# A change to a kernel

A Trainium2 kernel in raw Bass. Each change is traced through the code before it is run; then its result is given, and at the end why.

## The inputs

From the reference program:

~~~python
D_MODEL = 1024
BATCH = 1
SEQ = 256
DEPTH = 1
N_MEM = 256
MIX_WIDTH = D_MODEL
ML_HEADS = 4
ML_WIDTH = MIX_WIDTH // 2
ML_HEAD_DIM = ML_WIDTH // ML_HEADS
ML_CHUNK = 64
ML_CONV = 4
SWA_HEAD_DIM = 64
SWA_WIDTH = MIX_WIDTH - ML_WIDTH
SWA_HEADS = SWA_WIDTH // SWA_HEAD_DIM
SWA_KV_HEADS = SWA_HEADS // 4
SWA_GROUP = SWA_HEADS // SWA_KV_HEADS
SWA_KV_WIDTH = SWA_KV_HEADS * SWA_HEAD_DIM
WINDOW = 128
BLOCK = 128
REL_BUCKETS = 32
REL_MAX_DIST = 128
XA_HEADS = 4
XA_HEAD_DIM = D_MODEL // XA_HEADS
D_FF = 256 * ((8 * D_MODEL // 3 + 255) // 256)
FFN_CONV = 3
ALPHA = (2.0 * DEPTH) ** 0.25
BETA = (8.0 * DEPTH) ** -0.25
EPS = 1e-5
IN_SPLITS = (2 * ML_WIDTH, 3 * ML_WIDTH, 4 * ML_WIDTH, 4 * ML_WIDTH + ML_HEADS, 4 * ML_WIDTH + 2 * ML_HEADS, 4 * ML_WIDTH + 2 * ML_HEADS + SWA_WIDTH, 4 * ML_WIDTH + 2 * ML_HEADS + SWA_WIDTH + SWA_KV_WIDTH)
N_IN = IN_SPLITS[-1] + SWA_KV_WIDTH
f32 = jnp.float32
SC_WIDTH = D_MODEL // 4
SC_GROUPS = 4
SC_KERNEL = 3
def setup_inputs(seed=0):
    out = dict(first_inputs(seed))
    for name, value in second_inputs(seed + 1).items():
        if name != "x":
            out[name + "_2"] = value
    return out
def setup_inputs(seed=0):
    import zlib
    import numpy as np
    out = dict(_drawn_inputs(seed))
    spreads = {}
    factors = {'ml_conv_b': 8.0,
     'ml_i_bias': 42.468,
     'ml_norm_g': 4.99,
     'swa_sinks': 8.0,
     'ffn_conv_b': 5.156,
     'ssm_conv_b_2': 8.0,
     'ssm_d_2': 4.127,
     'ssm_norm_w_2': 5.217}
    for name, (base, spread) in spreads.items():
        noise = np.random.default_rng([zlib.crc32(name.encode()), seed]).standard_normal(out[name].shape)
        drawn = base * np.exp(spread * noise) if base else spread * noise
        out[name] = __import__('jax').numpy.asarray(drawn.astype(out[name].dtype))
    for name, factor in factors.items():
        out[name] = (out[name] * factor).astype(out[name].dtype)
    return out
~~~

## The kernel

This version passes the check below. Parts that the changes do not touch are left out, as marked.

~~~python
from contextlib import ExitStack
import numpy as np
import concourse.bass as bass
from concourse import mybir
F32 = mybir.dt.float32
F32R = mybir.dt.float32r
ALU = mybir.AluOpType
ACT = mybir.ActivationFunctionType
AX = mybir.AxisListType.X
T = 256
ALPHA = 2.0 ** 0.25
LN_EPS = 1e-5
RMS_EPS = 1e-6
# ... lines 14 to 18 left out
VEC = {}
# ... lines 20 to 31 left out
CON = {"ident": 0, "mneg": 128, "mstrict": 256, "tri": 384, "ones": 512, "o128": 640, "o256": 768,
       "o1024": 896}
NC_ = 897
class Queue:
    def __init__(self, sem):
        self.sem, self.n, self.todo, self.seen = sem, 0, [], {}
    def wait(self, *tokens):
        need = {}
        for t in tokens:
            if t is not None:
                k = id(t[0])
                if t[1] > self.seen.get(k, 0) and t[1] > need.get(k, (None, 0))[1]:
                    need[k] = t
        for k, (sem, v) in need.items():
            self.seen[k] = v
            self.todo.append(lambda e, s=sem, v=v: e.wait_ge(s, v))
    def do(self, fn, *tokens, inc=True):
        self.wait(*tokens)
# ... lines 50 to 53 left out
        self.todo.append(lambda e: fn(e).then_inc(self.sem, 1))
        return (self.sem, self.n)
    def now(self):
        return (self.sem, self.n)
class Bank:
    def __init__(self, ap):
        self.ap, self.free, self.held = ap, [], False
class Banks:
    def __init__(self, banks):
        self.banks, self.i = banks, 0
    def get(self):
        while True:
            b = self.banks[self.i % len(self.banks)]
            self.i += 1
            if not b.held:
                return b
def build(nc, A, out):
    with ExitStack() as ctx:
        def sb(name, cols, dt=F32):
# ... lines 73 to 75 left out
        PE, AC, DV, SP, GP = (Queue(sem(n)) for n in ("s_pe", "s_act", "s_dve", "s_sp", "s_pool"))
        con = sb("con", NC_)
# ... lines 78 to 81 left out
        X = sb("X", 2048)[:, :].rearrange("p (k t) -> p k t", t=T)
        INH = sb("INH", 2048, F32R)[:, :].rearrange("p (k t) -> p k t", t=T)
        INL = sb("INL", 2048, F32R)[:, :].rearrange("p (k t) -> p k t", t=T)
        HIH = sb("HIH", 22 * T, F32R)[:, :].rearrange("p (k t) -> p k t", t=T)
        HIL = sb("HIL", 22 * T, F32R)[:, :].rearrange("p (k t) -> p k t", t=T)
        SQ = sb("SQ", 1024)[:, :].rearrange("p (a n) -> p a n", a=2)
# ... lines 88 to 90 left out
        SMALL = sb("small", 448)
        CB = sb("cb", 1024)
        bk = [Bank(ctx.enter_context(nc.psum_tensor(f"ps{i}", [128, 512], F32))[:, :]) for i in range(8)]
        lin, att = Banks(bk[0:3]), Banks(bk[3:8])
        ROWS = [SQ[:, i // 2, (i % 2) * T:(i % 2 + 1) * T] for i in range(4)] + [st[:, i, :] for i in range(3)]
# ... lines 96 to 103 left out
        def C(name, n=128, p=128):
            return con[0:p, CON[name]:CON[name] + n]
        def V(name, i=0, n=1, p=128):
            return vec[0:p, VEC[name] + i:VEC[name] + i + n]
        def act(o, i, f, *w, **kw):
            return AC.do(lambda e: e.activation(o, i, f, **kw), *w)
        def tt(o, a, b, op, *w):
            return DV.do(lambda e: e.tensor_tensor(o, a, b, op), *w)
        def ts(o, a, s1, s2, op0, op1, *w):
            if op1 is None:
                return DV.do(lambda e: e.tensor_scalar(o, a, s1, None, op0), *w)
            return DV.do(lambda e: e.tensor_scalar(o, a, s1, s2, op0, op1), *w)
        def stt(o, a, s, b, op0, op1, *w):
            return DV.do(lambda e: e.scalar_tensor_tensor(out=o, in0=a, scalar=s, in1=b, op0=op0, op1=op1), *w)
        def copy(o, i, *w):
            return DV.do(lambda e: e.tensor_copy(o, i), *w)
        def recip(o, i, *w):
            return DV.do(lambda e: e.reciprocal(o, i), *w)
        def rstd(o, v, eps, *w):
            t = ts(o, v, eps, None, ALU.add, None, *w)
            return t, recip(o, o, act(o, o, ACT.Sqrt, t))
        def mm(o, l, r, *w, start=True, stop=True, inc=False):
            return PE.do(lambda e: e.matmul(o, l, r, start=start, stop=stop, skip_group_check=True), *w, inc=inc)
        def tr(o, i, ident, *w, inc=False):
            return PE.do(lambda e: e.transpose(o, i, ident), *w, inc=inc)
        nsem = [0]
        def dma(o, i, *w, s=None, q=None):
# ... lines 131 to 134 left out
            q.wait(*w)
            q.todo.append(lambda e: e.dma_start(o, i).then_inc(s, 16))
# ... lines 137 to 150 left out
        def add(key, w, c0, kt, mod=0, spread=False):
# ... lines 152 to 237 left out
        used = [0]
# ... lines 239 to 243 left out
        def load():
# ... lines 245 to 247 left out
            if plan[i][3] is None:
                rval[s] += 16
                dma(raw[:, s * 1024:(s + 1) * 1024], plan[i][1], *rfree[s], s=rsem[s])
            for ps, ks, cs, src in plan[i][1] if plan[i][3] is not None else ():
                rval[s] += 16
                dma(rawv(s)[ps, ks, cs], src, *rfree[s], s=rsem[s])
# ... lines 254 to 257 left out
        t_vec = dma(vec[:, :], A["vecs"])
        t_con = dma(con[:, :], A["consts"])
        t_cb = dma(CB[:, :], bass.AP(tensor=A["c"].tensor, offset=0, ap=[[0, 128], [1, 1024]]))
        MOD = SMALL[:, 168:424]
        GM = MOD[:, 72:104]
        t_sc = None
        hooks = []
        def mod_step(g, w, t):
# ... lines 266 to 275 stand in the diff
            i = staged[0]
            if i >= len(plan):
                return
            while loaded[0] <= min(i, len(plan) - 1):
                load()
            staged[0] += 1
            key, _, n, kind = plan[i]
            s, t = where[i]
            if kind is None:
                rfree[s] = [mod_step(key[1], raw[:, s * 1024:(s + 1) * 1024], t)]
                return
            src = rawv(s)[:, 0:n, :]
            if kind:
                h = nhl[0] % NHL
                nhl[0] += 1
                hi, lo, fr = hlv(hir, h)[:, 0:n, :], hlv(lor, h)[:, 0:n, :], hfree[h]
                assert fr is not None, "its last reader is not issued yet"
                hfree[h] = None
            else:
                h = None
                hi, lo, fr = HIH[:, key[1]:key[1] + n, :], HIL[:, key[1]:key[1] + n, :], []
            if kind == "pairs":
                for j in range(2):
                    sv = src.rearrange("p k (g j d) -> p k g j d", g=2, j=2)[:, :, :, j, :]
                    hv, lv = (x[:, :, 128 * j:128 * j + 128].rearrange("p k (g d) -> p k g d", g=2) for x in (hi, lo))
                    a = act(hv, sv, ACT.Copy, t, *fr)
                    b = tt(lv, sv, hv.bitcast(F32), ALU.subtract, t, a, *fr)
            else:
                a = act(hi, src, ACT.Copy, t, *fr)
                b = tt(lo, src, hi.bitcast(F32), ALU.subtract, t, a, *fr)
            rfree[s] = [a, b]
            where[i] = (h, a, b)
        def take(key, k0):
            while plan[used[0]][3] is None:
                used[0] += 1
            i = used[0]
            assert plan[i][0] == (key, k0), (plan[i][0], key, k0)
            used[0] += 1
            while staged[0] <= i:
                stage()
            n = sum(1 for p in plan[i + 1:staged[0]] if p[3] is not None)
            while n < AHEAD and staged[0] < len(plan) and (not plan[staged[0]][3] or hfree[nhl[0] % NHL] is not None):
                n += plan[staged[0]][3] is not None
# ... lines 319 to 324 left out
        class Inp:
            def __init__(self, hi, lo):
                self.hi, self.lo, self.tok, self.free = hi, lo, {}, []
            def put(self, k, n, src, *w):
                a = act(self.hi[:, k:k + n, :], src, ACT.Copy, *w, *self.free)
                b = tt(self.lo[:, k:k + n, :], src, self.hi[:, k:k + n, :].bitcast(F32), ALU.subtract,
                       a, *w, *self.free)
                for j in range(k, k + n):
                    self.tok[j] = (a, b)
                return b
        def three(o, lh, ll, rh, rl, start, stop):
            mm(o, lh, rh, start=start, stop=False)
            mm(o, lh, rl, start=False, stop=False)
            return PE.do(lambda e: e.matmul(o, ll, rh, start=False, stop=stop, skip_group_check=True), inc=stop)
# ... lines 339 to 346 left out
        def linears_g(keys, kt, x, outs=None):
            bs = [lin.get() for _ in keys]
            default = lambda p: [(p[:, 0:256], "f", lambda w, k: w[:, k, 0:128]),
                                 (p[:, 256:512], "f", lambda w, k: w[:, k, 128:256])]
            oo = [(outs or default)(b.ap) for b in bs]
            first = [True] * len(keys)
            done = [None] * len(keys)
            for b in bs:
# ... lines 355 to 365 stand in the diff
                            if kind == "f":
                                cv = rest[0]
                                done[c] = three(o, cv(hi, k), cv(lo, k), x.hi[:, kk, :], x.lo[:, kk, :], first[c], last)
                            else:
                                tk = slice(rest[0] * 128, rest[0] * 128 + 128)
                                cv = rest[1]
                                done[c] = three(o, x.hi[:, kk, tk], x.lo[:, kk, tk], cv(hi, k), cv(lo, k), first[c], last)
                            first[c] = False
                        if k == n - 1:
                            if not last:
                                fn = PE.todo.pop()
                                hfree[h] = [PE.do(fn)]
                            else:
                                hfree[h] = [done[c]]
                if k0 + HALF < kt:
                    yield
            return list(zip(bs, done))
# ... lines 383 to 387 left out
        def wide2(ap):
            return ap.rearrange("p (b t) -> p b t", t=T)
        xin = Inp(INH, INL)
        for t, (k, n) in zip(t_xs, ((0, 2), (2, 2), (4, 4))):
            xin.put(k, n, X[:, k:k + n, :], t)
            if k == 0:
                stage()
        def split(name, *w):
            src, hi, lo = vec[:, VEC[name]:VEC[name] + 64], HIH[:, 20, 0:64], HIL[:, 20, 0:64]
            a = act(hi, src, ACT.Copy, t_vec, *w)
            b = tt(lo, src, hi.bitcast(F32), ALU.subtract, a, *w)
            return (*(v.rearrange("p (k c) -> p k c", c=8) for v in (hi, lo)), (a, b))
        def conv2(o, ps, K, wname, bname, nb, i, *w):
            wv = lambda j, b: V(wname, j * nb + i + b)
            t = [None, None]
            for b in range(2):
                p = ps[:, b * T:(b + 1) * T]
                t[b] = act(o[:, b, :], p, ACT.Identity, *w, scale=wv(K - 1, b), bias=V(bname, i + b))
# ... lines 406 to 418 left out
        SQT = fat(4)
        SKV = fat(2)
# ... lines 421 to 424 left out
        def bias_table():
# ... lines 426 to 436 left out
            ts_ = []
            for h in range(8):
                src = bass.AP(tensor=sv.tensor, offset=h * 128 * 384 + 127, ap=[[383, 128], [1, 256]])
# ... lines 440 to 447 left out
        for c in range(4):
# ... lines 449 to 456 left out
            if c == 1:
                g = lin.get()
                PE.wait(*g.free, *tw)
# ... lines 460 to 474 left out
                Mx, FM = ab, fg
                t10 = DV.do(lambda e: e.tensor_tensor_scan(Mx, U, U, 0.0, ALU.max, ALU.max), t9)
                t_fm = tt(FM, Fc, Mx, ALU.add, t10)
# ... lines 478 to 488 left out
        def projections():
            def o_gate(c):
                b, t = yield from linear_g(("o", c), 8, xin)
                got["o", c] = act(OG[:, 2 * c:2 * c + 2, :], wide2(b.ap), ACT.Sigmoid, t)
# ... lines 493 to 499 left out
            got["skv"] = copy(SKV.rearrange("p a t -> p (a t)"), b.ap, t)
            b.free = [got["skv"]]
            yield
            for c in range(2):
                b, t = yield from linear_g(("sq", c), 8, xin)
                got["sq"] = copy(SQT[:, 2 * c:2 * c + 2, :], wide2(b.ap), t)
# ... lines 506 to 512 left out
            for c in range(4):
                b, t = yield from linear_g(("kv", c), 8, mem)
                b.free = [act(KC[:, 2 * c:2 * c + 2, :], wide2(b.ap), ACT.Copy, t)]
                t_kc.append(b.free[0])
                yield
            for c in range(4):
                b, t = yield from linear_g(("kv", 4 + c), 8, mem, lambda p: [
                    (p[:, 256 * m:256 * m + 256], "t", m, lambda w, k: w[:, k, :]) for m in range(2)])
                b.free = [act(VC[:, :, 256 * c:256 * c + 256], wide2(b.ap), ACT.Copy, t)]
                t_kc.append(b.free[0])
                yield
        at[0] = tmp0
        def ml_arena():
            return fa(3).rearrange("p (h n) -> p h n", h=2), fat(2), fat(2)
        ml_arenas = [ml_arena() for _ in range(2)]
        b = att.get()
# ... lines 529 to 560 stand in the diff
                t = mm(b0.ap[:, h * T:(h + 1) * T], QK[:, 4 + h0 + h, 0:128], QK[:, h0 + h, :], inc=h == 1)
            PE.wait(*b1.free)
            for h in range(2):
                tb = mm(b1.ap[:, h * 128:(h + 1) * 128], QK[:, 4 + h0 + h, 128:256], QK[:, h0 + h, 128:256], inc=h == 1)
            t = stt(AR[:, :, 0:256], wide2(b0.ap), 128 ** -0.5, AR[:, :, 0:256], ALU.mult, ALU.mult, t, tw)
            b0.free = [t]
            tS = stt(AR[:, :, 256:384], b1.ap[:, 0:256].rearrange("p (h n) -> p h n", h=2), 128 ** -0.5,
                     AR[:, :, 256:384], ALU.mult, ALU.mult, tb)
            b1.free = [tS]
# ... lines 570 to 602 stand in the diff
            yield 1
        def swa(gg, at0, fr, bo):
            at[0] = at0
            LG = fa(6).rearrange("p (j n) -> p j n", j=4)
            PT = fa(6).rearrange("p (x j q) -> p x j q", x=3, j=4)
            SM = SMALL[:, 8 + 80 * gg:40 + 80 * gg]
            mx, nm, rs, es = (SM[:, 8 * i:8 * i + 8].rearrange("p (n j) -> p n j", n=2) for i in range(4))
            P = slice(64 * gg, 64 * gg + 64)
            b0 = att.get()
            PE.wait(*b0.free, got["sq"], got["skv"])
            for j in range(4):
                t0 = mm(b0.ap[:, j * 128:(j + 1) * 128], SQT[P, j, 0:128], SKV[P, 0, 0:128], inc=j == 3)
            tl = stt(LG[:, :, 0:128], b0.ap.rearrange("p (j n) -> p j n", j=4), 0.125, BI[:, 4 * gg:4 * gg + 4, 128:256],
                     ALU.mult, ALU.add, t0, *t_bi, *fr)
            b0.free = [tl]
            for jj in range(2):
                b1 = att.get()
                PE.wait(*b1.free)
                for j in range(2):
                    t1_ = mm(b1.ap[:, j * 256:(j + 1) * 256], SQT[P, 2 * jj + j, 128:256], SKV[P, 0, 0:256], inc=j == 1)
                tl = stt(LG[:, 2 * jj:2 * jj + 2, 128:384], wide2(b1.ap), 0.125, BI[:, 4 * gg + 2 * jj:4 * gg + 2 * jj + 2, :],
# ... lines 624 to 631 left out
            tn_ = ts(nm, mx, -1.0, None, ALU.mult, None, ta_)
            for n in range(2):
                te = tt(es[:, n, :], sk, nm[:, n, :], ALU.add, tn_)
            for n in range(2):
                for j in range(4):
                    v = LG[:, j, 0:128] if n == 0 else LG[:, j, 128:384]
                    tx = act(v, v, ACT.Exp, tn_, te, bias=nm[:, n, j:j + 1], accum_out=rs[:, n, j:j + 1])
                if n == 0:
                    yield 1
            te = act(es, es, ACT.Exp)
# ... lines 642 to 649 left out
            for x in range(3):
                bt = att.get()
                PE.wait(*bt.free, tpr)
# ... lines 653 to 657 left out
            PE.wait(tpt, *bo[0].free, *bo[1].free)
# ... lines 659 to 662 left out
        def swa_end(bo):
            for n in range(2):
                tq = copy(SQT[:, :, n * 128:(n + 1) * 128], bo[n].ap.rearrange("p (j q) -> p j q", j=4), got["att", 0], got["att", 1])
# ... lines 666 to 678 left out
        fr = [PE.now(), DV.now(), AC.now()]
# ... lines 680 to 687 left out
        def resid(c, b, t, alpha=ALPHA):
            xc = X[:, 2 * c:2 * c + 2, :]
            t = stt(xc, xc, alpha, wide2(b.ap), ALU.mult, ALU.add, t, t_x)
# ... lines 691 to 696 left out
        DG = st[:, 2:4, :].rearrange("p a (m n) -> p a m n", m=2)
        SN = SMALL[:, 424:436]
        o1024 = con[:, CON["o1024"]:CON["o1024"] + 1]
        def preload(fn):
            act(SN[0:1, 11:12], con[0:1, CON["ones"]:CON["ones"] + 1], fn, t_con)
        def part(a, q, i, *w):
            b, n = stb["b"].ap, stb["n"]
            for which, v in ((0, a), (1, q)):
                if v is None:
                    continue
                PE.wait(w[which])
                for m in range(2):
                    col = (2 * which + m) * n + i
                    t = mm(b[:, col:col + 1], v[:, m * 128:(m + 1) * 128], o1024, inc=m == 1)
            return t
        def open_stats(n):
            stb["b"], stb["n"] = att.get(), n
            PE.wait(t_con, *stb["b"].free)
        def stats(c, src, t, mean):
            sq = SQ[:, int(c > 0), :].rearrange("p (b t) -> p b t", t=T)
            q = act(sq, src, ACT.Square, t, *sqf[int(c > 0)])
            if c == 0:
                stb["q"], stb["m"] = q, t
                return q
            if c < 3:
                stb["q"] = tt(SQ[:, 0, :], SQ[:, 0, :], SQ[:, 1, :], ALU.add, q, stb["q"])
                sqf[1] = [stb["q"]]
                if mean:
                    prev = X[:, 0:2, :] if c == 1 else XS_SUM
                    stb["m"] = tt(XS_SUM, prev, src, ALU.add, t, stb["m"], *sumf[0])
                if c == 2:
                    tq = tt(SQ[:, 0, 0:T], SQ[:, 0, 0:T], SQ[:, 0, T:2 * T], ALU.add, stb["q"])
                    tm = tt(st[:, 0, :], st[:, 0, :], st[:, 1, :], ALU.add, stb["m"]) if mean else None
# ... lines 730 to 736 stand in the diff
            tq = tt(SQ[:, 1, 0:T], SQ[:, 1, 0:T], SQ[:, 1, T:2 * T], ALU.add, q)
            t = part(st[:, 1, :] if mean else None, SQ[:, 1, 0:T], 1, tm, tq)
            sqf[1] = [t]
            sumf[0] = [t]
            return t
        def spread(v, i):
            dg = DG[:, i, :, :]
            t = tt(dg, C("ident").unsqueeze(1).to_broadcast([128, 2, 128]), v.unsqueeze(2).to_broadcast([128, 2, 128]),
                   ALU.mult, DV.now(), t_con, *dgf[i])
            b = att.get()
            t = mm(b.ap[:, 0:T], C("ones"), dg.rearrange("p m n -> p (m n)"), t, *b.free, inc=True)
# ... lines 748 to 750 left out
        def finish(mean, eps, t):
            b, n = stb["b"], stb["n"]
            bm = None
# ... lines 754 to 757 left out
            if mean:
                a = tt(SN[:, 8:10], SN[:, 0:2], SN[:, 0:2], ALU.mult, a)
                a = stt(SN[:, 2:4], SN[:, 2:4], eps, SN[:, 8:10], ALU.add, ALU.subtract, a)
                a = ts(SN[:, 2:4], SN[:, 2:4], eps, None, ALU.max, None, a)
            else:
                a = ts(SN[:, 2:4], SN[:, 2:4], eps, None, ALU.add, None, a)
            q = act(SN[:, 4:6], SN[:, 2:4], ACT.Sqrt, a)
            if mean:
                bm = spread(SN[:, 0:2], 0)
            recip(SN[:, 6:8], SN[:, 4:6], q)
            return bm, spread(SN[:, 6:8], 1)
# ... lines 769 to 783 stand in the diff
                    inp.tok[k + i] = (h, x)
                if dfree is not None:
                    dfree[k // 2 % 2] = [x]
                return x
            for k, n in UNITS:
                d = dst(k, n)
                a = src(k, n)
                fr = dfree[k // 2 % 2] if dfree is not None else []
                if bm is not None:
                    t = tt(d, a, over(bm[0].ap[:, 0:T], n), ALU.subtract, bm[1], *w, *fr)
# ... lines 794 to 800 stand in the diff
                        h = act(inp.hi[:, k + i, :], d[:, i, :], ACT.Identity, t, t_vec, *inp.free,
                                scale=gcol(k + i), bias=bcol(k + i))
                else:
                    h = square(k, n, d, t)
                if inp is None:
# ... lines 806 to 816 stand in the diff
            return apply(bm, br, xs, xs, lambda k: V(gn, k), lambda k: V(bn, k), inp, square=square)
        for c in range(4):
            b, t = linear(("wout", c), 8, mix)
            t = resid(c, b, t)
            t = stats(c, X[:, 2 * c:2 * c + 2, :], t, True)
        x1 = Inp(INH, INL)
        x1.free = [PE.now()]
# ... lines 824 to 828 left out
        SX = SMALL[:, 40:168]
        ph = [PE.now(), DV.now(), AC.now()]
        tqc = []
        two = linears([("xq", 0), ("xq", 1)], 8, x1)
        for c in range(4):
            b, t = two[c] if c < 2 else linear(("xq", c), 8, x1)
            tqc.append(copy(QC[:, 2 * c:2 * c + 2, :], wide2(b.ap), t, *ph))
            b.free = [tqc[-1]]
        oc = Inp(INH, INL)
        oc.free = [PE.now()]
        OCF = fat(8)
        def xattn():
# ... lines 841 to 844 left out
            for i in range(6):
                if i < 4:
                    h = i
                    b = att.get()
                    PE.wait(*b.free, tqc[h], *t_kc)
                    for n in range(2):
                        for d in range(2):
                            t = mm(b.ap[:, n * T:(n + 1) * T], QC[:, 2 * h + d, n * 128:(n + 1) * 128], KC[:, 2 * h + d, :],
                                   start=d == 0, stop=d == 1, inc=(n == 1 and d == 1))
                    mxx, nmx, rsx = (SX[:, 32 * h + 2 * k:32 * h + 2 * k + 2] for k in range(3))
                    t = DV.do(lambda e, b=b, mxx=mxx: e.tensor_reduce(mxx, wide2(b.ap), AX, ALU.max), t, *ph)
                    t = ts(nmx, mxx, -0.0625, None, ALU.mult, None, t)
                    for n in range(2):
                        te = act(PX[:, h % 2, n, :], b.ap[:, n * T:(n + 1) * T], ACT.Exp, t, *pf[h % 2], *ph, scale=0.0625,
                                 bias=nmx[:, n:n + 1], accum_out=rsx[:, n:n + 1])
# ... lines 860 to 864 left out
                if 1 <= i < 5:
                    h = i - 1
                    b = att.get()
                    PE.wait(*b.free, lg[h])
# ... lines 869 to 875 left out
                if i >= 2:
                    h = i - 2
                    b = att.get()
                    PE.wait(*b.free, pr[h])
# ... lines 880 to 895 left out
        x2.free = [PE.now()]
# ... lines 897 to 903 left out
        hid.free = [PE.now()]
# ... lines 905 to 908 left out
        def hid_put(c, t):
            gfree[c % NG] = [hid.put(2 * c, 2, GA[c % NG], t)]
# ... lines 911 to 923 left out
        for c in range(4):
            b, t = linear(("down", c), 22, hid)
            t = resid(c, b, t)
            t = stats(c, X[:, 2 * c:2 * c + 2, :], t, True)
        sqp = {}
        def square3(k, n, d, t):
            b = k // 2 % 2
            s_ = SQ[:, b, (k % 2) * T:(k % 2 + n) * T].rearrange("p (b t) -> p b t", t=T)
            for i in range(n):
                h = act(s_[:, i, :], d[:, i, :], ACT.Square, t, *sqf[b], scale=V("ln3_g", k + i), bias=V("ln3_b", k + i))
# ... lines 934 to 940 left out
        t_x3 = layer_norm("ln3_g", "ln3_b", None, t, square3)
        at[0] = 0
        ph = [PE.now(), DV.now(), AC.now()]
        def mod_bias(a, b):
            return tt(MOD[:, a:b], MOD[:, a:b], V("mod_b", a, b - a), ALU.add, DV.now())
        t_gm = stt(GM[:, 0:8], MOD[:, 8:16], 1.0, V("g_pre_mix", n=8), ALU.add, ALU.mult, mod_bias(0, 16))
        HB = fat(4)
        hb_free = [[], []]
# ... lines 949 to 955 stand in the diff
        at[0] = base2 = 0
        Z = fat(4)
        Q2, K2 = fat(2), fat(2)
        V2 = fa(2).rearrange("p (m c) -> p m c", m=2)
        XS = fat(4)
        BCT = fat(2)
# ... lines 962 to 965 left out
        def ev(name, dst, func=None, got=None):
            b, t = got or linear((name, 2), 8, h1)
            if func is not None:
                t = act(dst, wide2(b.ap), func, t)
            else:
                t = copy(dst, wide2(b.ap), t)
            b.free = [t]
            return t
        wh, wl, tw = split("w_dt", PE.now())
# ... lines 975 to 977 left out
        bdt = lin.get()
        PE.wait(*bdt.free, *tw)
        for k in range(8):
            tdt = three(bdt.ap[0:8, 0:T], wh[:, k, :], wl[:, k, :], h1.hi[:, k, :], h1.lo[:, k, :], k == 0, k == 7)
        b, t = linear(("v", 2), 8, h1, lambda p: [
            (p[:, 256 * m:256 * m + 256], "t", m, lambda w, k: w[:, k, :]) for m in range(2)])
        t_v2 = copy(V2, wide2(b.ap), t)
        b.free = [t_v2]
        dt, aa, ee, uu, ac, nac, one = (v[0:8, :] for v in ROWS)
        t = ts(dt, bdt.ap[0:8, 0:T], V("dtb", p=8), None, ALU.add, None, tdt)
        bdt.free = [t]
        t = act(aa, dt, ACT.Abs, t)
        t = act(ee, aa, ACT.Exp, t, scale=-1.0)
        ta = ts(uu, ee, 1.0, None, ALU.add, None, t)
        tl = act(aa, uu, ACT.Ln, ta)
        tb = stt(ee, uu, -1.0, ee, ALU.add, ALU.subtract, ta)
        tb2 = recip(uu, uu, tb, tl)
        tb3 = tt(ee, ee, uu, ALU.mult, tb2)
        t = tt(aa, aa, ee, ALU.subtract, tb3, tl)
        t = stt(dt, dt, 0.0, aa, ALU.max, ALU.add, t)
        t_dt = t
        an = ROWS[3][0:8, 0:1]
        tA = act(an, V("alog", p=8), ACT.Exp, tb3, t_dt)
        t = ts(aa, dt, an, -1.0, ALU.mult, ALU.mult, tA, t_dt)
        to = DV.do(lambda e: e.memset(one, 1.0))
        t_ac = DV.do(lambda e: e.tensor_tensor_scan(ac, one, aa, 0.0, ALU.mult, ALU.add), t, to)
        t_nac = ts(nac, ac, -1.0, None, ALU.mult, None, t_ac)
        t_xs = []
        silu = None
        for i, (n, dst) in enumerate((("xs0", XS[:, 0:2, :]), ("xs1", XS[:, 2:4, :]), ("bc", BCT))):
            b, t = linear((n, 2), 8, h1)
            tc = conv2(dst, b.ap, 4, "ssm_conv_w", "ssm_conv_b", 6, 2 * i, t)
            b.free = tc
            if silu:
                t_xs.append(silu())
            silu = lambda dst=dst, tc=tc: act(dst, dst, ACT.Silu, *tc)
            if i == 1:
                DC = MOD[:, 128:160].rearrange("p (x m h) -> p x m h", x=2, m=2)
                b = att.get()
                PE.wait(*b.free, t_nac, t_dt)
                for x, src in enumerate((dt, nac)):
                    for m in range(2):
                        t = tr(b.ap[:, 16 * x + 8 * m:16 * x + 8 * m + 8], src[:, m * 128:(m + 1) * 128], con[0:8, 0:8], inc=(x == 1 and m == 1))
                t_dc = copy(MOD[:, 128:160], b.ap[:, 0:32], t)
# ... lines 1022 to 1026 left out
        t = copy(SCC, wide2(b.ap), t)
        b.free = [t]
        t_xs.append(silu())
        b, t2_ = linear(("scx", 2), 8, h1)
        t = tt(SCC, SCC, wide2(b.ap), ALU.mult, t, t2_)
        b.free = [t]
# ... lines 1033 to 1041 left out
        b.free = [t]
# ... lines 1043 to 1046 left out
        GLS = fat(16)
        t_gl = {}
        t_br = {}
        def gates():
            def gate(c):
                b, t = yield from linear_g(("gl", c), 8, h1)
                dst = GLS[:, 2 * c:2 * c + 2, :] if c < 8 else GLC[:, 2 * c - 16:2 * c - 14, :]
                t_gl[c] = act(dst, wide2(b.ap), ACT.Sigmoid, t, *ph)
                b.free = [t_gl[c]]
                yield
            def branch(key, c, x, g):
                b, t = yield from linear_g((key, c), 2, x)
                dst = GLS[:, 2 * g:2 * g + 2, :]
                t_br[g] = tt(dst, dst, wide2(b.ap), ALU.mult, t, t_gl[g])
# ... lines 1061 to 1077 left out
        GLC = fat(8)
        def sbreak():
            fr = []
            ms = C("mstrict").unsqueeze(1).to_broadcast([128, 2, 128])
            for hp in range(2):
                b0 = [att.get(), att.get()]
                for h in range(2):
                    P = slice(64 * h, 64 * h + 64)
                    PE.wait(*b0[h].free, t_q2, t_k2)
                    mm(b0[h].ap[:, 0:256], K2[P, hp, 0:128], Q2[P, hp, :])
                    t = mm(b0[h].ap[:, 256:384], K2[P, hp, 128:256], Q2[P, hp, 128:256], inc=True)
                    tz = ts(ZT[:, h, :], b0[h].ap[:, 0:384], 0.125, None, ALU.mult, None, t, *fr)
# ... lines 1090 to 1102 stand in the diff
                mm(r3, C("tri"), LM[:, :, 0:256], start=True, stop=False)
                t = mm(r3[:, :, 128:256], C("ones"), LM[:, :, 256:384], start=False, stop=True, inc=True)
                s3 = bs.ap[:, 0:256].rearrange("p (h n) -> p h n", h=2)
                t2_ = mm(s3, C("tri"), LM[:, :, 256:384], *bs.free, inc=True)
                t = tt(ZT[:, :, 0:256], ZT[:, :, 0:256], r3, ALU.add, t, tz)
                br.free = [t]
                t = tt(ZT[:, :, 256:384], ZT[:, :, 256:384], s3, ALU.add, t2_)
                bs.free = [t]
                t = act(ZT, ZT, ACT.Exp, t)
# ... lines 1112 to 1114 left out
                bo = att.get()
                PE.wait(*bo.free, t, t_v2)
                for h in range(2):
                    P = slice(64 * h, 64 * h + 64)
                    cs = slice(hp * 128 + 64 * h, hp * 128 + 64 * h + 64)
                    mm(bo.ap[P, 0:256], V2[:, 0, cs], ZT[:, h, 0:256], start=True, stop=False)
                    t = mm(bo.ap[P, 128:256], V2[:, 1, cs], ZT[:, h, 256:384], start=False, stop=True, inc=h == 1)
                t = copy(Q2[:, hp, :], bo.ap[:, 0:256], t)
                bo.free = [t]
                yb.put(hp, 1, Q2[:, hp:hp + 1, :], t)
                fr = [t]
                yield 1
        def ssm():
            ARs = FA[:, sc_at * 256:(sc_at + 3) * 256].rearrange("p (h n) -> p h n", h=2)
            CBS = fa(2)[:, 0:384]
            for m in range(2):
                b = att.get()
                PE.wait(*b.free, *t_xs)
                for k in range(4):
                    t = tr(b.ap[:, k * 128:(k + 1) * 128], XS[:, k, m * 128:(m + 1) * 128], C("ident"), inc=k == 3)
                t_xd = tt(XD[:, m, :].rearrange("p (h d) -> p h d", h=8), b.ap.rearrange("p (h d) -> p h d", h=8),
                          MOD[:, 128 + 8 * m:136 + 8 * m].unsqueeze(2).to_broadcast([128, 8, 64]), ALU.mult, t, t_dc)
                b.free = [t_xd]
            yield 1
            fr = [t_ya]
            fc = []
            mn = C("mneg").unsqueeze(1).to_broadcast([128, 2, 128])
            for gi in range(2):
                P = slice(64 * gi, 64 * gi + 64)
                b = att.get()
                PE.wait(*b.free)
# ... lines 1146 to 1149 left out
                for hp in range(2):
                    h0 = 4 * gi + 2 * hp
                    b = att.get()
                    PE.wait(*b.free, t_ac)
# ... lines 1154 to 1160 left out
                    for h in range(2):
                        act(ARs[:, h, 0:256], ARs[:, h, 0:256], ACT.Exp, t, t_dc, bias=MOD[:, 144 + h0 + h:145 + h0 + h])
                        te = act(ARs[:, h, 256:384], ARs[:, h, 256:384], ACT.Exp, bias=MOD[:, 152 + h0 + h:153 + h0 + h])
                    t = tt(ARs, ARs, CBS.unsqueeze(1).to_broadcast([128, 2, 384]), ALU.mult, te, t_cb)
                    yield 2
                    bo = att.get()
                    PE.wait(*bo.free, t, t_xd)
                    for h in range(2):
                        P2_ = slice(64 * h, 64 * h + 64)
                        cs = slice((h0 + h) * 64, (h0 + h) * 64 + 64)
                        mm(bo.ap[P2_, 0:256], XD[:, 0, cs], ARs[:, h, 0:256], start=True, stop=False)
                        to_ = mm(bo.ap[P2_, 128:256], XD[:, 1, cs], ARs[:, h, 256:384], start=False, stop=True, inc=h == 1)
                    fr = [to_]
                    kb = h0 // 2
                    t = stt(XS[:, kb, :], XS[:, kb, :], V("ssm_d", kb), bo.ap[:, 0:256], ALU.mult, ALU.add, to_)
# ... lines 1176 to 1179 left out
                y2 = XS[:, 2 * gi:2 * gi + 2, :]
                tq = act(Z[:, 2 * gi:2 * gi + 2, :], y2, ACT.Square, t)
                yield 2
                b = att.get()
                PE.wait(*b.free, tq)
                for k in range(2):
                    t = mm(b.ap[:, 0:256], C("o256"), Z[:, 2 * gi + k, :], start=k == 0, stop=k == 1, inc=k == 1)
                t0, t = rstd(Z[:, 2 * gi, :], b.ap[:, 0:256], RMS_EPS, t)
                b.free = [t0]
                for k in range(2):
                    t2_ = stt(XS[:, 2 * gi + k, :], XS[:, 2 * gi + k, :], V("ssm_norm_w", 2 * gi + k), Z[:, 2 * gi, :],
                              ALU.mult, ALU.mult, t)
                yc.put(2 * gi, 2, y2, t2_)
# ... lines 1193 to 1196 left out
            pass
        at[0] = tmp3
        mg = Inp(HIH[:, 8:16, :], HIL[:, 8:16, :])
        for c in range(4):
            SGC = GLC[:, 2 * c:2 * c + 2, :]
            b, t = linear(("yc", c), 4, yc)
# ... lines 1203 to 1228 stand in the diff
                    h = act(s_, X[:, 2 * c:2 * c + 2, :], ACT.Square, a2, *sqf[c % 2])
                    if c == 0:
                        open_stats(8)
                    for i in range(2):
                        sqp["t"] = part(None, s_[:, i, :], 2 * c + i, None, h)
                    sqf[c % 2] = [sqp["t"]]
                if last:
                    outs[-1] = dma(out.rearrange("(k p) t -> p k t", p=128)[:, 2 * c:2 * c + 2, :], X[:, 2 * c:2 * c + 2, :], a2)
            return outs
        t_md = mod_bias(16, 40)
        stt(GM[:, 8:16], MOD[:, 32:40], 1.0, V("g_pre_ffn", n=8), ALU.add, ALU.mult, t_md)
        t_gm = tt(GM[:, 16:24], MOD[:, 16:24], V("g_post_mix", n=8), ALU.mult, t_md)
        o = post("wo", 8, mg, 16, mof, False)
        h2 = Inp(INH, INL)
# ... lines 1243 to 1249 stand in the diff
        gfree = [[DV.now(), AC.now()] for _ in range(NG)]
        hd = Inp(HIH, HIL)
        hd.free = [PE.now()]
        two = linears([("fi", 0), ("fi", 11)], 8, h2)
        for c in range(11):
            s = c % NG
            b, t = linear(("fi", c), 8, h2) if c else two[0]
            tg = act(GT[s], wide2(b.ap), ACT.Silu, t, *gfree[s])
            b.free = [tg]
            if c:
                gfree[(c - 1) % NG] = [hd.put(2 * c - 2, 2, GT[(c - 1) % NG], tm_)]
            b, t = linear(("fi", 11 + c), 8, h2) if c else two[1]
            tm_ = tt(GT[s], GT[s], wide2(b.ap), ALU.mult, t, tg)
            b.free = [tm_]
        hd.put(20, 2, GT[10 % NG], tm_)
        mof = [DV.now(), AC.now()]
        t_gm = tt(GM[:, 24:32], MOD[:, 40:48], V("g_post_ffn", n=8), ALU.mult, mod_bias(40, 48))
        o = post("fo", 22, hd, 24, mof, True)
        SP.wait(*o)
        assert used[0] == len(plan)
# ... lines 1270 to 1283 left out
        def _(e):
            for f in AC.todo:
# ... lines 1286 to 1313 left out
def _vecs(a):
    v = np.zeros((128, NV), np.float32)
    def cols(name, x):
# ... lines 1317 to 1356 left out
~~~

## The check

Each version is built for the chip and then run in the instruction-level simulator with its race detector on. The run must end, and the outputs must be finite and agree with the reference within bounds. A version can fail by a data race, a semaphore race, a deadlock, NaN or inf, wrong values, a read of memory that it has not written, or a refusal by the build. The simulator fills memory that was never written with NaN and refuses most reads of bytes that still belong to an earlier tile. The race detector takes semaphore waits and drains, with what follows from them, as order. Queue order serves between TensorE's matmuls and transposes, except in the row-tile case below; on another engine it does not order a compute instruction's write after an earlier compute instruction's read, whatever the distance. It also counts as data races, when nothing orders them, two engines on one PSUM bank and 32-partition quadrant, reads included; two matmuls from different row tiles of one tiling mode into one bank and quadrant; and two Pool instructions in which different Q7 cores both read or both write the same 16 partitions, the cores being counted from each operand's start partition. A wait on an engine's compute instruction covers its earlier compute instructions. Most reads of SBUF or PSUM bytes last written under another tensor's name are refused, padding included.

## Change 1, to the kernel above

~~~diff
--- before.py
+++ after.py
@@ -266,10 +266,11 @@
             col = MOD[:, g:g + 1]
             return DV.do(lambda e: e.scalar_tensor_tensor(out=w, in0=w, scalar=1.0, in1=CB[:, :], op0=ALU.mult,
                                                           op1=ALU.mult, accum_out=col), t, t_sc)
+        tiles = [0]
         def soon(n, fn):
-            hooks.append((used[0] + n, fn))
+            hooks.append((tiles[0] + n, fn))
         def run_hooks():
-            for h in [h for h in hooks if used[0] >= h[0]]:
+            for h in [h for h in hooks if tiles[0] >= h[0]]:
                 hooks.remove(h)
                 h[1]()
         def stage():
@@ -355,11 +356,12 @@
                 PE.wait(*b.free)
             for k0 in range(0, kt, HALF):
                 n = min(HALF, kt - k0)
-                run_hooks()
                 ws = [weights(key, k0) for key in keys]
                 for k in range(n):
                     kk = k0 + k
                     last = kk == kt - 1
+                    tiles[0] += 1
+                    run_hooks()
                     for c, (h, hi, lo, ta, tb) in enumerate(ws):
                         PE.wait(ta, tb, *x.tok[kk])
                         for o, kind, *rest in oo[c]:
@@ -529,32 +531,37 @@
         PE.wait(t9, t_con, *b.free)
         for m in range(2):
             t = tr(b.ap[:, 4 * m:4 * m + 4], U[:, m * 128:m * 128 + 128], con[0:4, 0:4], inc=(m == 1))
+        PE.wait(t_fm)
+        for m in range(2):
+            t = tr(b.ap[:, 8 + 4 * m:12 + 4 * m], FM[:, m * 128:m * 128 + 128], con[0:4, 0:4], inc=(m == 1))
         t_uc = copy(UC, b.ap[:, 0:8].rearrange("p (m h) -> p m h", m=2), t)
-        b.free = [t_uc]
+        EC = SMALL[:, 152:160].rearrange("p (h m) -> p h m", m=2)
+        t_em = act(EC, b.ap[:, 8:16].rearrange("p (m h) -> p h m", m=2), ACT.Exp, t, scale=-1.0)
+        b.free = [t_uc, t_em]
+        def across(cols, dg, *w):
+            t = tt(dg.rearrange("p h (m n) -> p (h m) n", m=2), C("ident").unsqueeze(1).to_broadcast([128, 4, 128]),
+                   cols.unsqueeze(2).to_broadcast([128, 4, 128]), ALU.mult, *w)
+            b = att.get()
+            return b, mm(b.ap, C("ones"), dg.rearrange("p h t -> p (h t)"), t, *b.free, inc=True)
         def mlstm(hp):
             AR, EM, DN = ml_arenas[hp]
             fr = t_bi
             h0 = 2 * hp
-            bm, bf = att.get(), att.get()
+            bm = att.get()
             PE.wait(*bm.free, t10)
             for h in range(2):
                 tm = mm(bm.ap[:, h * T:(h + 1) * T], con[0:4, h0 + h:h0 + h + 1].to_broadcast([4, 128]), Mx, inc=h == 1)
-            PE.wait(*bf.free, t_fm)
-            for h in range(2):
-                tf = mm(bf.ap[:, h * T:(h + 1) * T], con[0:4, h0 + h:h0 + h + 1].to_broadcast([4, 128]), FM, inc=h == 1)
             m3 = wide2(bm.ap)
             mn = C("mneg").unsqueeze(1).to_broadcast([128, 2, 128])
             a1 = tt(AR[:, :, 0:128], m3[:, :, 0:128], mn, ALU.add, tm, *fr)
             a2 = tt(AR[:, :, 256:384], m3[:, :, 128:256], mn, ALU.add)
             a3 = copy(AR[:, :, 128:256], m3[:, :, 128:256])
             bm.free = [a3]
-            t_em = act(EM, wide2(bf.ap), ACT.Exp, tf, *fr, scale=-1.0)
-            bf.free = [t_em]
             tw = None
             for h in range(2):
                 act(AR[:, h, 0:256], AR[:, h, 0:256], ACT.Exp, a3, t_uc, *fr, scale=-1.0, bias=UC[:, 0, h0 + h:h0 + h + 1])
                 tw = act(AR[:, h, 256:384], AR[:, h, 256:384], ACT.Exp, scale=-1.0, bias=UC[:, 1, h0 + h:h0 + h + 1])
-            yield 2
+            yield 1
             b0, b1 = att.get(), att.get()
             PE.wait(*t_qk.values(), *b0.free)
             for h in range(2):
@@ -570,33 +577,50 @@
             yield 1
             bd, bn = att.get(), att.get()
             PE.wait(tS, t_v, *bd.free)
-            d3, n3 = wide2(bd.ap), wide2(bn.ap)
-            mm(d3, C("ones"), AR[:, :, 0:256], start=True, stop=False)
-            td = mm(d3[:, :, 128:256], C("ones"), AR[:, :, 256:384], start=False, stop=True, inc=True)
+            n3 = wide2(bn.ap)
+            one = con[:, CON["ones"]:CON["ones"] + 1]
+            for h in range(2):
+                for m, blocks in enumerate(((0,), (1, 2))):
+                    for i in blocks:
+                        td = mm(bd.ap[:, 2 * h + m:2 * h + m + 1], AR[:, h, i * 128:(i + 1) * 128], one,
+                                start=i < 2, stop=i != 1, inc=h == 1 and i == 2)
             PE.wait(*bn.free)
             for h in range(2):
                 cs = slice((h0 + h) * 128, (h0 + h + 1) * 128)
                 mm(n3[:, h, :], VM[:, 0, cs], AR[:, h, 0:256], start=True, stop=False)
                 tn = mm(n3[:, h, 128:256], VM[:, 1, cs], AR[:, h, 256:384], start=False, stop=True, inc=h == 1)
-            t = act(DN, d3, ACT.Abs, td, *fr)
+            dc = SMALL[:, 128 + 4 * hp:132 + 4 * hp]
+            t = act(dc, bd.ap[:, 0:4], ACT.Abs, td)
             bd.free = [t]
-            t = tt(DN, DN, EM, ALU.max, t, t_em)
-            t = recip(DN, DN, t)
-            tH = tt(EM, n3, DN, ALU.mult, t, tn)
-            bn.free = [tH]
-            yield 2
+            t = tt(dc, dc, EC[:, h0:h0 + 2, :].rearrange("p h m -> p (h m)"), ALU.max, t, t_em)
+            t = recip(dc, dc, t)
+            th = act(EM, n3, ACT.Copy, tn, *fr)
+            bn.free = [th]
+            bd, td = across(dc, DN, t, *fr)
+            yield 1
+            tH = tt(EM, EM, wide2(bd.ap), ALU.mult, td, th)
+            bd.free = [tH]
+            yield 1
             bu = att.get()
             H2 = EM.rearrange("p h t -> p (h t)")
             t = mm(bu.ap, C("o128"), H2, tH, *bu.free, inc=True)
             tc = tt(H2, H2, bu.ap, ALU.subtract, t)
             bu.free = [tc]
-            tq = act(DN, EM, ACT.Square, tc)
+            tq = act(DN, EM, ACT.Square, tc, td)
             yield 1
             bv = att.get()
-            t = mm(bv.ap, C("o128"), DN.rearrange("p h t -> p (h t)"), tq, *bv.free, inc=True)
-            t0, t = rstd(DN, wide2(bv.ap), LN_EPS, t)
+            PE.wait(tq, *bv.free)
+            for h in range(2):
+                for m in range(2):
+                    t = mm(bv.ap[:, 2 * h + m:2 * h + m + 1], DN[:, h, m * 128:(m + 1) * 128],
+                           con[:, CON["o128"]:CON["o128"] + 1], inc=h == 1 and m == 1)
+            vc = SMALL[:, 136 + 4 * hp:140 + 4 * hp]
+            t0, t = rstd(vc, bv.ap[:, 0:4], LN_EPS, t)
             bv.free = [t0]
-            t = tt(EM, EM, DN, ALU.mult, t)
+            bv, t = across(vc, DN, t)
+            yield 1
+            t = tt(EM, EM, wide2(bv.ap), ALU.mult, t)
+            bv.free = [t]
             for h in range(2):
                 to = stt(OG[:, h0 + h, :], EM[:, h, :], V("ml_norm_g", h0 + h), OG[:, h0 + h, :], ALU.mult, ALU.mult, t, got["o", hp])
             tp = mix.put(h0, 2, OG[:, h0:h0 + 2, :], to)
@@ -730,7 +754,7 @@
                     def early():
                         open_stats(2)
                         sqf[0] = sumf[0] = [part(st[:, 0, :] if mean else None, SQ[:, 0, 0:T], 0, tm, tq)]
-                    soon(1, early)
+                    soon(6, early)
                     preload(ACT.Sqrt)
                 return tq if c == 2 else stb["q"]
             tm = tt(st[:, 1, :], src[:, 0, :], src[:, 1, :], ALU.add, t) if mean else None
@@ -769,15 +793,19 @@
         UNITS = ((0, 1), (1, 1), (2, 2), (4, 2), (6, 2))
         def over(ap, n):
             return ap.unsqueeze(1).to_broadcast([128, n, T])
-        def apply(bm, br, src, dst, gcol, bcol, inp, *w, dfree=None, square=None):
+        def apply(bm, br, src, dst, gcol, bcol, inp, *w, dfree=None, square=None, ready=None):
             br, tr_ = br
-            pend, last, held = None, None, []
+            pend, held, fin = None, [], {}
             def tail(u, a, h):
                 k, n = u
                 d = dst(k, n)
                 for i in range(n):
-                    x = ts(d[:, i, :], d[:, i, :], gcol(k + i), bcol(k + i), ALU.mult, ALU.add, a, t_vec, h)
+                    if k == 0:
+                        x = ts(d[:, i, :], d[:, i, :], gcol(k + i), bcol(k + i), ALU.mult, ALU.add, a, t_vec, h)
+                    else:
+                        x = act(d[:, i, :], d[:, i, :], ACT.Identity, a, t_vec, scale=gcol(k + i), bias=bcol(k + i))
                 if inp is None:
+                    fin.update({k + i: x for i in range(n)})
                     return x
                 x = tt(inp.lo[:, k:k + n, :], d, inp.hi[:, k:k + n, :].bitcast(F32), ALU.subtract, x, h, *inp.free)
                 for i in range(n):
@@ -794,7 +822,7 @@
                     bm[0].free = [t]
                     t = tt(d, d, over(br.ap[:, 0:T], n), ALU.mult, tr_, t)
                 else:
-                    t = tt(d, a, over(br.ap[:, 0:T], n), ALU.mult, tr_, *w, *fr)
+                    t = tt(d, a, over(br.ap[:, 0:T], n), ALU.mult, tr_, *w, *(ready[k + i] for i in range(n)), *fr)
                 br.free = [t]
                 if inp is not None:
                     for i in range(n):
@@ -806,11 +834,11 @@
                     held.append(((k, n), t, h))
                     continue
                 if pend:
-                    last = tail(*pend)
+                    tail(*pend)
                 pend = ((k, n), t, h)
             for p in held:
-                last = tail(*p)
-            return last if inp is None else tail(*pend)
+                tail(*p)
+            return fin if inp is None else tail(*pend)
         def layer_norm(gn, bn, inp, t, square=None):
             bm, br = finish(True, LN_EPS, t)
             xs = lambda k, n: X[:, k:k + n, :]
@@ -949,7 +977,7 @@
         def pre_norm(gi, si, inp, t):
             _, br = finish(False, RMS_EPS, t)
             apply(None, br, lambda k, n: X[:, k:k + n, :], lambda k, n: HB[:, k % 4:k % 4 + n, :],
-                  lambda k: GM[:, gi + k:gi + k + 1], lambda k: MOD[:, si + k:si + k + 1], inp, t_gm, t_x3, dfree=hb_free)
+                  lambda k: GM[:, gi + k:gi + k + 1], lambda k: MOD[:, si + k:si + k + 1], inp, t_gm, dfree=hb_free, ready=t_x3)
         h1 = Inp(INH, INL)
         h1.free = [PE.now()]
         pre_norm(0, 0, h1, sqp["t"])
@@ -1090,13 +1118,14 @@
                     b0[h].free = [tz]
                 ta = act(LK, ZT, ACT.Abs, tz, *fr)
                 t = act(LK, LK, ACT.Exp, ta, scale=-1.0)
+                yield 1
                 t = act(LK, LK, ACT.Ln, t, bias=1.0)
                 t = stt(LK, ZT, 0.0, LK, ALU.max, ALU.add, t)
                 tlm = ts(LM[:, :, 128:256], LK[:, :, 128:256], -1.0, None, ALU.mult, None, t, *fr)
                 tlm = stt(LM[:, :, 0:128], LK[:, :, 0:128], -1.0, ms, ALU.mult, ALU.mult)
                 tlm = stt(LM[:, :, 256:384], LK[:, :, 256:384], -1.0, ms, ALU.mult, ALU.mult)
                 tz = tt(ZT, ZT, LK, ALU.subtract, t)
-                yield 2
+                yield 1
                 br, bs = att.get(), att.get()
                 r3 = wide2(br.ap)
                 PE.wait(*br.free, tlm)
@@ -1203,26 +1232,29 @@
             t = tt(SGC, SGC, wide2(b.ap), ALU.mult, t, t_gl[8 + c])
             b.free = [t]
             t = tt(SGC, GLS[:, 2 * c:2 * c + 2, :], SGC, ALU.add, t, t_br[c])
-            mg.put(2 * c, 2, SGC, t)
+            if c:
+                mg.put(*done)
+            done = (2 * c, 2, SGC, t)
+        mg.put(*done)
         at[0] = base2
         MO = fat(8)
         mof = [PE.now(), DV.now(), AC.now()]
         def post(key, kt, inp, gi, waits, last):
             for c in range(4):
                 b, t = linear((key, c), kt, inp)
-                t = copy(MO[:, 2 * c:2 * c + 2, :], wide2(b.ap), t, *waits)
-                b.free = [t]
-                ts_ = stats(c, MO[:, 2 * c:2 * c + 2, :], t, False)
+                for i in range(2):
+                    k = 2 * c + i
+                    tm_ = act(MO[:, k, :], b.ap[:, i * T:(i + 1) * T], ACT.Copy, t, t_gm, *waits, scale=GM[:, gi + k:gi + k + 1])
+                ts_ = stats(c, wide2(b.ap), t, False)
+                b.free = [AC.now()]
             _, (br, t) = finish(False, RMS_EPS, ts_)
             outs = []
-            sqn = {}
             for c in range(4):
                 m2 = MO[:, 2 * c:2 * c + 2, :]
-                a = tt(m2, m2, over(br.ap[:, 0:T], 2), ALU.mult, t)
+                a = tt(m2, m2, over(br.ap[:, 0:T], 2), ALU.mult, t, tm_)
                 br.free = [a]
-                for b_ in range(2):
-                    k = 2 * c + b_
-                    a2 = stt(X[:, k, :], MO[:, k, :], GM[:, gi + k:gi + k + 1], X[:, k, :], ALU.mult, ALU.add, a, t_gm)
+                xc = X[:, 2 * c:2 * c + 2, :]
+                a2 = tt(xc, m2, xc, ALU.add, a)
                 outs.append(a2)
                 if not last:
                     s_ = SQ[:, c % 2, :].rearrange("p (b t) -> p b t", t=T)
@@ -1243,7 +1275,7 @@
         h2.free = [PE.now()]
         HB = MO[:, 0:4, :]
         hb_free[:] = [[DV.now()]] * 2
-        t_x3 = o[-1]
+        t_x3 = {k: o[k // 2] for k in range(8)}
         pre_norm(8, 24, h2, sqp["t"])
         at[0] = base2 + 8
         GT = [fat(2) for _ in range(NG)]
~~~

### Trace

1. Hunks in order.
 - `tiles` replaces `used` as the hook clock, and `run_hooks()` moves into the k loop.
 - Preparing mLSTM: FM is transposed into columns 8:16 of the bank that holds U's transposes. New EC is `SMALL[:, 152:160]`, and new helper `across` takes an att bank.
 - `mlstm`: bank `bf` goes; `dc` (SMALL 128:136 over both hp) and `vc` (136:144) hold column statistics; EM and DN change roles; yields change.
 - `soon(1)` becomes `soon(6)`.
 - `apply`: the tail's scale-and-bias moves from Vector to Scalar for k > 0; it returns dict `fin`, used through `ready`.
 - `pre_norm`: `t_x3` becomes per-k.
 - `sbreak`: one yield moves.
 - `mg.put` is delayed by one c.
 - `post`: evacuation on Scalar with the GM scale, statistics read PSUM, `b.free = [AC.now()]`.

2. Hooks. For `post("wo", 8, ...)`, the hook is set after c=2 at tiles+6. c=3 runs eight k trips, and trip 6 meets `tiles[0] >= h[0]`. `early` then issues `part` before c=3's own statistics. With kt=22 or 8 in "down" and "wout" the same count fits. `early` takes an att bank while the open accumulation is in a lin bank, so the zero regions differ. `PE.todo.pop()` still pops a matmul, as the hook runs before the trip's matmuls. What `weights` does is left out. No fault is visible.

3. FM transposes. `tr(b.ap[:, 8 + 4 * m:12 + 4 * m], FM[...], con[0:4, 0:4])` writes columns 8:12 and 12:16, after `PE.wait(t_fm)`. EC[h, m] reads column 8+4m+h, which matches. The shapes are [128,4,2] on both sides. The values are right.

4. Who touches that bank next, and in which order?
 `t_uc = copy(UC, b.ap[:, 0:8]..., t)` is on Vector and waits on PE's last transpose.
 `t_em = act(EC, b.ap[:, 8:16]..., ACT.Exp, t, scale=-1.0)` is on Scalar and waits on the same `t`. Does anything put one after the other? The Scalar instruction names no `t_uc`, and the Vector copy is issued without any Scalar token. No instruction stands between them. Both become ready at one PE semaphore value. Both read all 128 partitions of one bank `b`, hence all four quadrants. The Trainium skill's PSUM page says that two engines on one bank and quadrant collide even when both read, and at disjoint columns. `b.free = [t_uc, t_em]` protects only the next writer. The pair is unordered in every schedule, so this is a data race.

5. `across`. DN viewed as [128,4,128] times the identity, with `cols` [128,4] broadcast, then `C("ones")` as stationary: output column (block, n) holds cols[n, block] on every partition. 512 fp32 columns is one bank. `t, *b.free` order it. The first use passes `*fr`; the second writes DN after the column matmuls read it. `rstd` waits on the last of those, so `t` implies it.

6. Denominator columns, h=0: i=0 goes to column 0 with start and stop; i=1 goes to column 1 with start; i=2 goes to column 1 with start False. h=1 repeats with columns 2 and 3. The accumulating pair is adjacent, so no later start clears its bit in between, and a start clears bits only, not data. Blocks 1 and 2 are the s-halves for t in 128:256. The sum is right. The order (h m) in `dc` agrees with EC's slice.

7. EM and DN. `th = act(EM, n3, ACT.Copy, tn, *fr)` writes EM, `tH` waits td and th, and `tq` writes DN after `td`, the matmul that read DN. Closed. SMALL 128:160 lies clear of swa's 8:40 and 88:120; `SX` 40:168 comes later behind `ph`. UC's columns are left out.

8. `apply`. For k > 0, `h = act(inp.hi[:, k + i, :], d[:, i, :], ...)` reads d on Scalar, and the tail's `x = act(d[:, i, :], d[:, i, :], ACT.Identity, a, t_vec, ...)` writes d on Scalar. The old Vector form waited on `h`; the new one drops it. Is the write ordered after that read? Take unit (1,1): `h` waits t1 and `x` waits `a`=t1. Between them Scalar issues unit (2,2)'s hi reads, waiting t2. Vector reaches t2 after the lo subtraction of unit 0, which waited only unit 0's `h`. Nothing Scalar has waited on covers unit 1's `h`. The check states that queue order does not serve a write after an earlier read there. This is a second data race if the check counts the pair, and the square path has the same shape: `square3` reads d, then the tail writes it.

9. `ready[k + i]`: `fin` is filled at each tail's `inp is None` return, for k = 0..7 including the held units, provided each reaches a tail. Unit (0,1) uses `ts`, the others `act`. For the second call, `{k: o[k // 2]}` covers all eight. The keys close.

10. `post`. Both `act` copies and the Square of `stats(c, wide2(b.ap), t, False)` are on Scalar, so the bank has one reading engine; `AC.now()` covers the last read. With mean False no Vector read of `src` happens. The multiply waits `tm_`, the c=3 copy, which covers the earlier ones. The scale commutes: GM·MO·rstd equals the old product, and the statistics use the unscaled PSUM. `t_gm` is waited on.

11. `mg.put(*done)` for c=1..3 then once more gives four puts, each with its own SGC view and token. The `sbreak` yield changes only interleaving; LK's in-place Ln stays on its queue behind the same chain.

12. Weighing. The values look right throughout, so wrong numbers are not the forecast. The collision between `t_uc` and `t_em` is met first and holds on every schedule; the dropped wait on `h` in `apply` comes later and, if the check counts it, is of the same class. The forecast is a data race, first reported on the bank holding the U and FM transposes.

Verdict before the run: it fails with a data race (chance of passing: 5 in 100).

### Result

The version failed with a data race.

~~~text
PsumBankConflict: PSUM bank conflict (core 0): Activation READ(ps4) and the earlier DVE READ(ps4) both use PSUM bank 4, partitions 0-31, and nothing orders them: the earlier instruction is DVE instruction #60 and engine Activation is only synchronized with DVE instructions through #53.
Prior Instruction I-9601 : DVE TensorCopy wait:S[s_pe]>=23 out=[dt.float32@small_set:[[448, 128], [1, 8]]] in=[dt.float32@ps4_set:[[512, 128], [1, 8]]]  update:S[s_dve]++1
Current Instruction I-8182 : ACT Activation wait:S[s_pe]>=23 out=[dt.float32@small_set+152:[[448, 128], [1, 8]]] in=[dt.float32@ps4_set+8:[[512, 128], [1, 4], [4, 2]], 0, -1, 0] func=ActivationFunctionType.Exp  update:S[s_act]++1
~~~

## Trying a fix

Step 4 found this fault: DVE #60, `t_uc`, and the Activation `t_em` both wait `s_pe>=23` and read ps4, while Activation is synchronized only through DVE #53. `t_em` has to wait for `t_uc`. Step 8's missing `h` is mended in `tail` too.

~~~diff
--- before.py
+++ after.py
@@ -537,5 +537,5 @@
         t_uc = copy(UC, b.ap[:, 0:8].rearrange("p (m h) -> p m h", m=2), t)
         EC = SMALL[:, 152:160].rearrange("p (h m) -> p h m", m=2)
-        t_em = act(EC, b.ap[:, 8:16].rearrange("p (m h) -> p h m", m=2), ACT.Exp, t, scale=-1.0)
+        t_em = act(EC, b.ap[:, 8:16].rearrange("p (m h) -> p h m", m=2), ACT.Exp, t, t_uc, scale=-1.0)
         b.free = [t_uc, t_em]
         def across(cols, dg, *w):
@@ -804,5 +804,5 @@
                         x = ts(d[:, i, :], d[:, i, :], gcol(k + i), bcol(k + i), ALU.mult, ALU.add, a, t_vec, h)
                     else:
-                        x = act(d[:, i, :], d[:, i, :], ACT.Identity, a, t_vec, scale=gcol(k + i), bias=bcol(k + i))
+                        x = act(d[:, i, :], d[:, i, :], ACT.Identity, a, t_vec, h, scale=gcol(k + i), bias=bcol(k + i))
                 if inp is None:
                     fin.update({k + i: x for i in range(n)})
~~~

With `t_uc` as a token the Exp starts after the Vector copy, which waits only on PE, so no cycle arises. In `tail`, `h` is issued earlier, so its wait can be met and orders the in-place write after the reads. Neither line adds storage. The main remaining risk is the bank from `across`, kept over `yield 1` without `held`: the left-out scheduler may let other generators take it again before its read. A pass is more likely than not. Chance of passing: 76 in 100.

The patched version passed the check.

The run confirms that the two edits together pass the check; the patched version was not run on a chip. The `t_uc` token cures the reported collision and gives up only the overlap of the copy with the Exp. No run proves a race for the `h` token to answer. The bank risk in the forecast, a guess at the left-out scheduler, did not show.

## Why change 1 failed

The deciding rule is in the PSUM page and in the check's text: two engines may not use one bank and 32-partition quadrant at once, reads against reads included. Before the change this bank had one reader, `t_uc`; the negative exponential read a separate bank, `bf`.

The fault can show on a chip: the PSUM page measured Scalar-read with Vector-read in one bank and quadrant raising `PSUM_COLLISION`, status 1004, mostly with wrong data. How often this short pair would overlap is not run.

The trace in hindsight. Step 4 decided it. Step 8's "This is a second data race", and step 12 where it calls the dropped wait on `h` "of the same class", are not shown by either result: the first reported only the bank conflict, and the patched version carries both tokens. Whether a left-out line orders the pair, such as the loop body after `for f in AC.todo:`, stays open. Step 2 left `weights` open and step 7 left UC's columns open; the pass shows no fault the check sees in either.

To carry over. When a change packs a second result into a PSUM bank and evacuates it on another engine, check that waits, direct or through other instructions, order the two engines' accesses wherever they share a 32-partition quadrant, even if both only read and their columns are disjoint.
